# A change to a kernel

A Trainium2 kernel in raw Bass. Each change is traced through the code before it is run; then its result is given, and at the end why.

## The inputs

From the reference program:

~~~python
D_MODEL = 1024
BATCH = 1
SEQ = 1024
DEPTH = 2
GRID_W = 64
CTX_LEN = 256
HEAD_DIM = 64
A_HEADS = (3 * D_MODEL) // (8 * HEAD_DIM)
A_WIDTH = A_HEADS * HEAD_DIM
B_WIDTH = D_MODEL // 4
HYENA_ORDER = 2
C_HEADS = (3 * D_MODEL) // (8 * HEAD_DIM)
C_KV_HEADS = 2
C_WIDTH = C_HEADS * HEAD_DIM
C_KV_WIDTH = C_KV_HEADS * HEAD_DIM
MIX_WIDTH = A_WIDTH + B_WIDTH + C_WIDTH
SPLIT_SIZES = (A_WIDTH, A_WIDTH, A_WIDTH, A_WIDTH, (HYENA_ORDER + 1) * B_WIDTH, B_WIDTH, C_WIDTH, C_KV_WIDTH, C_KV_WIDTH, C_WIDTH)
IN_WIDTH = 4 * A_WIDTH + (HYENA_ORDER + 2) * B_WIDTH + 2 * C_WIDTH + 2 * C_KV_WIDTH
NA_KH = 8
NA_KW = 16
WINDOW = 128
C_BLOCK = 128
ROPE_BASE = 10000.0
HY_EMB = 33
HY_BANDS = (HY_EMB - 1) // 2
HY_FILTER_WIDTH = 64
HY_SHORT = 3
HY_FAST_DECAY = 0.3
HY_SLOW_DECAY = 1.5
HY_TARGET = 1e-2
RMS_EPS = 1e-6
NEG_INF = -1e30
kernel_name = 'hybrid_natten_hyena_swa_prefix_block'
_drawn_inputs = setup_inputs
def setup_inputs(seed: int = 0) -> dict:
    key = jax.random.key(seed)
    ks = jax.random.split(key, 22)
    f32 = jnp.float32
    def nrm(k, shape, s):
        return s * jax.random.normal(k, shape, f32)
    return {
        'x': nrm(ks[0], (BATCH, SEQ, D_MODEL), 1.0),
        'c': nrm(ks[1], (BATCH, D_MODEL), 1.0),
        'ctx': nrm(ks[2], (BATCH, CTX_LEN, D_MODEL), 1.0),
        'c_ctx': nrm(ks[3], (D_MODEL,), 1.0),
        'norm_g': 1.0 + nrm(ks[4], (DEPTH, D_MODEL), 0.02),
        'w_ada': nrm(ks[5], (DEPTH, D_MODEL, 3 * D_MODEL), 0.5 * D_MODEL ** -0.5),
        'b_ada': nrm(ks[6], (DEPTH, 3 * D_MODEL), 0.01),
        'w_in': nrm(ks[7], (DEPTH, D_MODEL, IN_WIDTH), D_MODEL ** -0.5),
        'w_out': nrm(ks[8], (DEPTH, MIX_WIDTH, D_MODEL), MIX_WIDTH ** -0.5),
        'na_rpb': nrm(ks[9], (DEPTH, A_HEADS, 2 * NA_KH - 1, 2 * NA_KW - 1), 0.1),
        'hy_conv_w': nrm(ks[10], (DEPTH, HY_SHORT, (HYENA_ORDER + 1) * B_WIDTH), HY_SHORT ** -0.5),
        'hy_conv_b': nrm(ks[11], (DEPTH, (HYENA_ORDER + 1) * B_WIDTH), 0.01),
        'hy_w1': nrm(ks[12], (DEPTH, HY_EMB, HY_FILTER_WIDTH), 1.0),
        'hy_b1': nrm(ks[13], (DEPTH, HY_FILTER_WIDTH), 0.1),
        'hy_freq1': 1.0 + nrm(ks[14], (DEPTH, HY_FILTER_WIDTH), 0.01),
        'hy_w2': nrm(ks[15], (DEPTH, HY_FILTER_WIDTH, HY_FILTER_WIDTH), HY_FILTER_WIDTH ** -0.5),
        'hy_b2': nrm(ks[16], (DEPTH, HY_FILTER_WIDTH), 0.1),
        'hy_freq2': 1.0 + nrm(ks[17], (DEPTH, HY_FILTER_WIDTH), 0.01),
        'hy_w3': nrm(ks[18], (DEPTH, HY_FILTER_WIDTH, 2 * HYENA_ORDER * B_WIDTH), HY_FILTER_WIDTH ** -0.5),
        'hy_d': nrm(ks[19], (DEPTH, HYENA_ORDER, B_WIDTH), 0.3),
        'sink': nrm(ks[20], (DEPTH, C_HEADS), 1.0),
        'final_g': 1.0 + nrm(ks[21], (D_MODEL,), 0.02),
    }
def setup_inputs(seed=0):
    import zlib
    import numpy as np
    out = dict(_drawn_inputs(seed))
    spreads = {}
    factors = {'ctx': 3.101,
     'norm_g': 4.897,
     'b_ada': 3.219,
     'na_rpb': 53.8,
     'hy_conv_b': 5.076,
     'hy_freq1': 2.859,
     'hy_freq2': 8.0,
     'sink': 8.0,
     'final_g': 7.619}
    for name, (base, spread) in spreads.items():
        noise = np.random.default_rng([zlib.crc32(name.encode()), seed]).standard_normal(out[name].shape)
        drawn = base * np.exp(spread * noise) if base else spread * noise
        out[name] = jnp.asarray(drawn.astype(out[name].dtype))
    for name, factor in factors.items():
        out[name] = (out[name] * factor).astype(out[name].dtype)
    return out
~~~

## The kernel

This version passes the check below. Parts that the changes do not touch are left out, as marked.

~~~python
import math
from contextlib import ExitStack
import numpy as np
import concourse.bass as bass
from concourse import mybir
F32 = mybir.dt.float32
ALU = mybir.AluOpType
ACT = mybir.ActivationFunctionType
P = 128
D = 1024
KC = D // P
SEQ, CTX = 1024, 256
TOK = SEQ + CTX
NT, NTC = SEQ // P, CTX // P
DEPTH = 2
GRID = 64
CH = 256
HD = 64
QSCALE = HD ** -0.5
EPS = 1e-6
NEG = -1e30
LOWEST = -3.0e38
N_ADA, N_PB, N_Q, N_K, N_V, N_G, N_OUT = 24, 6, 6, 4, 4, 8, 8
RING = 4
N_EARLY = 2 * KC
LATE = ([(0, "ada", b) for b in range(N_EARLY, N_ADA)] + [(1, "ada", b) for b in range(N_EARLY)],
        [(1, "ada", b) for b in range(N_EARLY, N_ADA)])
LATE_PER = (2, 1)
LATE_FIRST = len(LATE[0]) - LATE_PER[0] * (N_Q + N_K)
def stream():
    stage = lambda l, name, n: [(l, name, b) for b in range(n)]
    out = []
    for l in range(DEPTH):
        late = list(LATE[l])
        out += stage(l, "pb", N_PB) + stage(l, "g", N_G)
        if l == 0:
            out, late = out + late[:LATE_FIRST], late[LATE_FIRST:]
        for block in stage(l, "q", N_Q) + stage(l, "k", N_K):
            out, late = out + [block] + late[:LATE_PER[l]], late[LATE_PER[l]:]
        out += stage(l, "v", N_V) + stage(l, "out", N_OUT)
    return out
STREAM = stream()
STREAM_AT = {block: i for i, block in enumerate(STREAM)}
assert len(STREAM) % RING == 0 and all(i % 2 == 0 for (_, name, b), i in STREAM_AT.items() if b == 0 and name in ("pb", "out"))
MIX_B, MIX_A, MIX_C = 0, 2, 5
C_HEAD_ORDER = (0, 3, 1, 4, 2, 5)
SLOT_R = (0, 8, 4, 2, 6, 1, 3, 7, 5)
NS_MAIN, NS_CTX = 9, 3
DFT_START = [0, 2, 4, 7, 10, 13, 16, 19, 22]
N_DFT = 25
SQ5, C1, S1 = math.sqrt(0.5), math.cos(math.pi / 8), math.sin(math.pi / 8)
TWO_PI_A, TWO_PI_B = 6.28125, 0.0019340515136718750
TWO_PI_C = 2 * math.pi - TWO_PI_A - TWO_PI_B
ROUND = 12582912.0
def dft_tables():
    p = np.arange(P, dtype=np.float64)
    fwd, inv = [], []
    for slot, r in enumerate(SLOT_R):
        theta = 2 * np.pi * (p[:, None] * r / 2048 + p[:, None] * p[None, :] / P)
        c, s = np.cos(theta), np.sin(theta)
        g = (1.0 if r in (0, 8) else 2.0) / 2048
        fwd += [c, -s] if slot < 2 else [c, s, -s]
        inv += [g * c.T, -g * s.T] if slot < 2 else [g * c.T, g * s.T, -g * s.T]
    pack = lambda m: np.stack(m, 1).astype(np.float32)
    return pack(fwd), pack(inv)
def rope_tables():
    pos = np.arange(SEQ)
    row, col = pos // GRID, pos % GRID
    inv = 10000.0 ** (-np.arange(16) / 16.0)
    cos, sin = np.zeros((P, SEQ)), np.zeros((P, SEQ))
    for d in range(P):
        e = d % HD
        ang = (row if e < 32 else col) * inv[e % 16]
        cos[d] = np.cos(ang)
        sin[d] = np.sin(ang) * (-1 if e % 32 < 16 else 1)
    return cos.astype(np.float32), sin.astype(np.float32)
# ... lines 77 to 106 left out
def build(nc, A):
    ctx = ExitStack()
    with ctx:
        def sb(name, shape):
            return ctx.enter_context(nc.sbuf_tensor(name, shape, F32))
        act_t = sb("act_t", [P, KC, TOK])
        mix = sb("mix", [P, KC, TOK])
        ring = sb("ring", [P, RING, KC, P])
        R_SIZE = 26000
        region = sb("region", [P, R_SIZE])
        ident = sb("ident", [P, P])
        ones = sb("ones", [P, P])
# ... lines 119 to 127 left out
        ps = ctx.enter_context(nc.psum_tensor("ps", [P, 8, 512], F32))
        def view(start, *shape):
            n = int(np.prod(shape))
            assert start + n <= R_SIZE, (start, shape)
            v = region[:, start:start + n]
            if len(shape) == 2:
                v = v.rearrange("p (a b) -> p a b", b=shape[1])
            if len(shape) == 3:
                v = v.rearrange("p (a b c) -> p a b c", b=shape[1], c=shape[2])
            return v
        sq = view(12288, 3, 512)
        rstd = view(1536, TOK)
        spec = view(0, NS_MAIN, 2, CH)
        khat = view(4608, NS_MAIN, 2, CH)
        decay = view(4608, 2 * NT, CH)
        z_tm = view(9216, NT + NTC, CH)
        x1_tm = view(11776, NT + NTC, CH)
        dft_f = view(14336, N_DFT, P)
        dft_i = view(17536, N_DFT, P)
        PAD = TOK + 4
# ... lines 148 to 182 left out
        def sem(name):
            return ctx.enter_context(nc.semaphore(name))
        L2 = range(DEPTH)
        def per_layer(name):
            return [sem(f"{name}{l}") for l in L2]
        consts_in, consts_set, cond_in, silu_ready = sem("consts_in"), sem("consts_set"), sem("cond_in"), sem("silu_ready")
        early_in, early_done = [sem(f"early_in{k}") for k in range(KC)], sem("early_done")
        x_loaded = [sem(f"x_loaded{k}") for k in range(KC)]
        slot_in = [sem(f"slot_in{s}") for s in range(RING)]
        block_done = sem("block_done")
        block_taken = sem("block_taken")
        sq_ready = [sem(f"sq_ready{l}") for l in range(DEPTH + 1)]
        sq_used = [sem(f"sq_used{l}") for l in range(DEPTH + 1)]
        ms_ready, std_ready = sem("ms_ready"), sem("std_ready")
        ada_ready, scaled, h_ready = sem("ada_ready"), per_layer("scaled"), per_layer("h_ready")
        pads_set, dft_in, pc_ready, conv_ready = sem("pads_set"), per_layer("dft_in"), per_layer("pc_ready"), per_layer("conv_ready")
        tp_ready, tp_taken = per_layer("tp_ready"), per_layer("tp_taken")
        fl_in, dec_in, drow_in = per_layer("fl_in"), per_layer("dec_in"), per_layer("drow_in")
        mlp_mm, arg_ready, hid_ready = per_layer("mlp_mm"), per_layer("arg_ready"), per_layer("hid_ready")
        tap_mm, tap_ready, tsq_ready, tsq_used = (per_layer(x) for x in ("tap_mm", "tap_ready", "tsq_ready", "tsq_used"))
        en_ready, rt_ready = per_layer("en_ready"), per_layer("rt_ready")
        bf_ready, x_mm, x_taken, prod_ready = (per_layer(x) for x in ("bf_ready", "x_mm", "x_taken", "prod_ready"))
        y_part, w_mm, w_taken = (per_layer(x) for x in ("y_part", "w_mm", "w_taken"))
# ... lines 206 to 212 left out
        g_mm, g_taken, mix_gated = (per_layer(x) for x in ("g_mm", "g_taken", "mix_gated"))
# ... lines 214 to 220 left out
        def back_tiles(isctx):
            return [(b, NT, NTC) for b in range(2)] if isctx else [(b, t, 4) for b in range(2) for t in (0, 4)]
        class Steps:
            def __init__(self, eng):
                self.eng, self.open, self.at = eng, {}, {}
            def __call__(self, ins, sem=None):
                s = vec_step if sem is None else sem
                self.at[s.name] = self.at.get(s.name, 0) + 1
                ins.then_inc(s, 1)
                self.open[s.name] = (s, self.at[s.name])
            def join(self):
                for s, n in self.open.values():
                    self.eng.wait_ge(s, n)
                self.open = {}
        def ntok(l):
            return TOK if l == 0 else SEQ
        def norm_parts(n):
            return [(0, SEQ), (SEQ, TOK)][:1 if n == SEQ else 2]
        def norm_order(n):
            parts = [(k, t, 512, 6 + t // 512) for k in range(KC) for t in range(0, SEQ, 512)]
            return parts + [(k, SEQ, CTX, 2) for k in range(KC) if n > SEQ]
        def groups(n):
            return [(t, min(512, n - t)) for t in range(0, n, 512)]
        TAKEN = N_PB + N_Q + N_K + N_OUT
        def taken_before(l, stage):
            return l * TAKEN + dict(pb=0, q=N_PB, k=N_PB + N_Q, out=TAKEN - N_OUT, end=TAKEN)[stage]
        def gate_parts(l):
            return [(b, t, w) for b in range(N_G) for t, w in groups(ntok(l))]
        def done_at(l, stage):
            return STREAM_AT[l, stage, 0]
        def fills(l, isctx):
            return (1, 0, 1, 2) if isctx else (2, 3, 1, 3) if l == 0 else (2, 3, 0, 3)
        def time_tiles(l):
            return [(0, 4), (4, 4), (8, 2)] if l == 0 else [(0, 4), (4, 4)]
        def sq_t(i):
            return room[:, 16 + 2 * (i % 2):18 + 2 * (i % 2)].rearrange("p a b -> p (a b)")
        def jobs(l):
            main = [(False, o, NS_MAIN, NT) for o in range(2)]
            return main + ([(True, o, NS_CTX, NTC) for o in range(2)] if l == 0 else [])
        def q_tiles(l):
            near = {0: 0, 1: 0, 6: 4, 7: 4}
            a = [(j, near[j], 4) if j in near else (j, j - 2, 5) for j in range(NT)]
            c = [(j, max(j - 1, 0), 2 if j in (0, NT - 1) else 3) for j in range(NT)]
            x = [(NT + j, 0, 0) for j in range(NTC)] if l == 0 else []
            return [(kind, *where, *tile) for kind, tiles in (("A", a), ("C", c), ("A", x), ("C", x)) for tile in tiles
                    for where in [(MIX_A, None, 0) if kind == "A" else (MIX_C, N_K - 1, 384)]]
        def steps_of(tiles):
            return 2 + sum(2 * (2 if n else 1) + (2 if kind == "C" else 1) for kind, _, _, _, _, _, n in tiles)
        def sinks_of(tiles, units):
            return sum(tiles[k // 2][0] == "C" for k in range(units))
        before = [(0, 0, 0)]
# ... lines 272 to 275 left out
        def chunks(tile):
            first, n = tile[5:]
            return [(i * P, NT + i) for i in range(NTC)] + [(CTX + i * P, first + i) for i in range(n)]
        block = ctx.enter_context(nc.Block())
        @block.sync
        def _(sp):
            for k in range(KC):
                if k >= 2:
                    sp.wait_ge(early_in[k - 2], 16)
                sp.dma_start(early_w[k], A["early"][k]).then_inc(early_in[k], 16)
            for s in range(RING):
                sp.dma_start(ring[:, s].rearrange("p k m -> p (k m)"), A["weights"][s]).then_inc(slot_in[s], 16)
            with sp.Fori(1, len(STREAM) // RING) as i:
                for s in range(RING):
                    sp.wait_ge(block_done, i * RING + (s + 1 - RING))
                    sp.dma_start(ring[:, s].rearrange("p k m -> p (k m)"),
                                 A["weights"][bass.ds(i * RING + s, 1)].rearrange("a p f -> (a p) f")
                                 ).then_inc(slot_in[s], 16)
        @block.gpsimd
        def _(pool):
# ... lines 296 to 305 left out
            for l in L2:
# ... lines 307 to 345 left out
                for h in range(6):
                    for par in range(2):
                        pool.dma_start(t_raw[64 * par:64 * par + 64, h].rearrange("p a b -> p (a b)"),
                                       A["rpb"][l, h, :, 1 - par:15 - par].rearrange("p a b -> p (a b)")
                                       ).then_inc(traw_in[l], 16)
                pool.wait_ge(neg_ready, before[l][0] + 4 * len(q_tiles(l)) + 2 * NT)
                for b in range(2):
                    pool.wait_ge(g_stored[l][b], 16 * (len(gate_parts(l)) // 2))
                for m in range(N_G):
                    if m >= 2:
                        pool.wait_ge(mix_gated[l], m - 1)
                    pool.dma_start(g_in[:, m % 2, 0:ntok(l)], A["gates"][m, :, 0:ntok(l)]).then_inc(g_in_in[l][m % 2], 16)
                if l:
                    pool.wait_ge(x_stored, 16 * KC)
                pool.wait_ge(mix_gated[l], 1)
                for m in range(KC):
                    if m >= 2:
                        pool.wait_ge(block_taken, taken_before(l, "out") + m - 1)
                    pool.dma_start(x_in[:, m % 2], A["x_mid" if l else "x_blocks"][m]).then_inc(xin_in[l][m % 2], 16)
                    if l == 0 and m >= 1:
                        pool.wait_ge(block_taken, taken_before(l, "out") + m)
                        pool.dma_start(A["x_mid"][m - 1], act_t[:, m - 1]).then_inc(x_stored, 16)
                if l == 0:
                    pool.wait_ge(block_taken, taken_before(l, "end"))
                    pool.dma_start(A["x_mid"][KC - 1], act_t[:, KC - 1]).then_inc(x_stored, 16)
            for m in range(KC):
                pool.wait_ge(fin_ready, m + 1)
# ... lines 373 to 376 left out
        def _(pe):
            mm, tr = nc.tensor.matmul, nc.tensor.transpose
            at = [0]
            def over_blocks(n, emit):
                done = 0
                while done < n:
                    turns, base = (n - done) // RING, at[0] // RING
                    if at[0] % RING == 0 and turns >= 2:
                        with pe.Fori(0, turns) as i:
                            for s in range(RING):
                                pe.wait_ge(slot_in[s], (i + (base + 1)) * 16)
                                emit(i * RING + (done + s), s)
                        done += turns * RING
                        at[0] += turns * RING
                    else:
                        s = at[0] % RING
                        pe.wait_ge(slot_in[s], 16 * (base + 1))
                        emit(done, s)
                        done += 1
                        at[0] += 1
            def project(src, n, first_taken, src_ready=None, per_chunk=1):
                def emit(idx, s, parity=None):
                    parity = s % 2 if parity is None else parity
                    if first_taken or not isinstance(idx, int) or idx >= 2:
                        pe.wait_ge(block_taken, idx + (first_taken - 1))
                    for k in range(KC):
                        if src_ready is not None and isinstance(idx, int) and idx == 0:
                            pe.wait_ge(src_ready, (k + 1) * per_chunk)
                        for gi, (t, w) in enumerate(groups(n)):
                            last = mm(ps[:, 3 * parity + gi, 0:w], ring[:, s, k], src[:, k, t:t + w],
                                      start=(k == 0), stop=(k == KC - 1))
                    last.then_inc(block_done, 1)
                return emit
            def sum_of_squares(l, n, first, count):
                for i, (k, t, w, bank) in list(enumerate(norm_order(n)))[first:first + count]:
                    pe.wait_ge(sq_ready[l], i + 1)
                    mm(ps[:, bank, 0:w], ones[:], sq[:, i % 3, 0:w],
                       start=(k == 0), stop=(k == KC - 1)).then_inc(sq_used[l], 1)
            def transform(mats, slot, bank, inverse):
                m0, out = DFT_START[slot], ps[:, bank]
                if slot < 2 and not inverse:
                    mm(out[:, 0:CH], mats[:, m0], spec[:, slot, 0], start=True, stop=True)
                    return mm(out[:, CH:], mats[:, m0 + 1], spec[:, slot, 0], start=True, stop=True)
                if slot < 2:
                    mm(out[:, 0:CH], mats[:, m0], spec[:, slot, 0], start=True, stop=False)
                    return mm(out[:, 0:CH], mats[:, m0 + 1], spec[:, slot, 1], start=False, stop=True)
                plus, minus = (m0 + 2, m0 + 1) if inverse else (m0 + 1, m0 + 2)
                mm(out, mats[:, m0], spec[:, slot].rearrange("p a c -> p (a c)"), start=True, stop=False,
                   skip_group_check=True)
                mm(out[:, 0:CH], mats[:, plus], spec[:, slot, 1], start=False, stop=False, skip_group_check=True)
                return mm(out[:, CH:], mats[:, minus], spec[:, slot, 0], start=False, stop=True, skip_group_check=True)
            def hyena(l, fill):
                net = taps = bf = xn = wn = 0
                for ji, (isctx, o, ns, nt) in enumerate(jobs(l)):
                    if o == 0:
                        pe.wait_ge(fl_in[l], 16 * (4 + isctx))
                        pe.wait_ge(block_taken, taken_before(l, "q"))
                        for gi, (t, w) in enumerate(groups(nt * P)):
                            last = mm(ps[:, gi, 0:w], w12[0:66, 0], feats[0:66, t:t + w], start=True, stop=True)
                        last.then_inc(mlp_mm[l], 1)
                        pe.wait_ge(hid_ready[l], net + 1)
                        for gi, (t, w) in enumerate(groups(nt * P)):
                            last = mm(ps[:, 2 + gi, 0:w], w12[:, 1], mlp[2][:, t:t + w], start=True, stop=True)
                        last.then_inc(mlp_mm[l], 1)
                        net += 2
                        pe.wait_ge(hid_ready[l], net)
                    if isctx and o == 0:
                        pe.wait_ge(yt_taken[l], 4)
                    for i in range(nt):
                        if taps >= 2:
                            pe.wait_ge(tap_ready[l], taps - 1)
                        for e in range(2):
                            t = 2 * i + e
                            last = mm(ps[:, 4 + taps % 2, e * CH:(e + 1) * CH], hid[:, (t % nt) * P:(t % nt + 1) * P],
                                      (w3f if t < nt else w3r)[:, o * CH:(o + 1) * CH], start=True, stop=True)
                        last.then_inc(tap_mm[l], 1)
                        taps += 1
                    for i in range(nt):
                        pe.wait_ge(tsq_ready[l], taps - nt + i + 1)
                        mm(ps[:, 1], ones[:], sq_t(i), start=(i == 0), stop=(i == nt - 1)).then_inc(tsq_used[l], 1)
                    if ji == 0:
                        pe.wait_ge(dft_in[l], 32)
# ... lines 459 to 495 left out
                    def keys(kb, t0, n):
                        if kb is None:
                            return k_fm[:, bass.ds(pr, 1), t0:t0 + n].rearrange("p a b -> p (a b)")
                        return k_fm[:, kb, t0:t0 + n]
# ... lines 500 to 513 left out
                    def transpose_p(k):
                        pe.wait_ge(p_ready, u0 + (k + 1))
                        if k >= 1:
                            pe.wait_ge(pt_dve, u0 + k)
                            pe.wait_ge(pt_act, u0 + k)
                        cs = chunks(tiles[k // 2])
                        half = (len(cs) + 1) // 2
                        for c, (col, _) in enumerate(cs):
                            bank, at_col = (4, c) if c < half else (5, c - half)
                            last = tr(ps[:, bank, at_col * P:(at_col + 1) * P], p_sb[:, k % 2, col:col + P], ident[:])
                        last.then_inc(pt_ready, 1)
# ... lines 525 to 538 left out
                    def transpose_o(w):
                        pe.wait_ge(on_ready, u0 + (2 * w + 2))
                        tr(ps[:, 6 + w % 2, P:2 * P], o_sb[:, w % 2], ident[:]).then_inc(ot_ready, 1)
# ... lines 542 to 551 left out
            def ada_block(bank):
                def emit(idx, s):
                    out = ps[:, bank, 2 * idx:2 * idx + 2] if isinstance(idx, int) else ps[:, bank, bass.ds(idx * 2, 2)]
                    for k in range(KC):
                        last = mm(out, ring[:, s, k], silu_c[:, k], start=(k == 0), stop=(k == KC - 1))
                    last.then_inc(block_done, 1)
                return emit
# ... lines 559 to 561 left out
                def one(i, p):
                    shift = lambda a, n: n if i is None else i * a + n
                    for e in range(each):
                        pos = start + p * each + e
                        s = pos % RING
                        pe.wait_ge(slot_in[s], shift(16 * body * each // RING, 16 * (pos // RING + 1)))
                        if e == 0:
                            emit(shift(body, first + p), s, (first + p) % 2)
                        else:
                            late(shift(body * late_per, ordinal + p * late_per + e - 1), s)
# ... lines 572 to 580 left out
            def gate_filler(l):
                parts, done = gate_parts(l), [0]
                def fill(n):
                    for _ in range(min(n, len(parts) - done[0])):
# ... lines 585 to 595 left out
                        if t + w == ntok(l):
                            last.then_inc(block_done, 1)
                            at[0] += 1
                        else:
                            last.then_inc(g_mm[l], 1)
                return fill
            pe.wait_ge(consts_set, 1)
            pe.wait_ge(silu_ready, 1)
            for l in L2:
                n = ntok(l)
                if l == 0:
                    for part in range(KC):
                        pe.wait_ge(early_in[part], 16)
                        w = early_w[part].rearrange("p (b k m) -> p b k m", b=2, k=KC)
                        for b in range(2):
                            col = 2 * (2 * part + b)
                            for k in range(KC):
                                last = mm(ps[:, 5, col:col + 2], w[:, b, k], silu_c[:, k], start=(k == 0), stop=(k == KC - 1))
                        last.then_inc(early_done, 1)
                        sum_of_squares(l, TOK, 2 * part, 2)
                    sum_of_squares(l, TOK, 2 * KC, KC)
                def to_time(b):
                    pe.wait_ge(conv_ready[l], b + 1)
                    for gi, (t0, w) in enumerate(time_tiles(l)):
                        c = b * len(time_tiles(l)) + gi
                        if c >= 2:
                            pe.wait_ge(tp_taken[l], c - 1)
                        for t in range(t0, t0 + w):
                            col = 1 + t * P + (2 if t >= NT else 0)
                            last = tr(ps[:, 6 + c % 2, (t - t0) * P:(t - t0 + 1) * P], pc_out[:, b % 2, col:col + P], ident[:])
                        last.then_inc(tp_ready[l], 1)
                if l == 0:
                    pe.wait_ge(consts_in, 16 * 6)
                emit = project(act_t, n, taken_before(l, "pb"), h_ready[l], 2)
                def pb_block(idx, s):
                    emit(idx, s)
                    if 1 <= idx <= 4:
                        to_time(idx - 1)
                for b in range(N_PB):
# ... lines 635 to 637 left out
                    at[0] += 1
                pe.wait_ge(tp_taken[l], 4 * len(time_tiles(l)))
                fill = gate_filler(l)
                hyena(l, fill)
                fill(len(gate_parts(l)))
                pe.wait_ge(g_taken[l], len(gate_parts(l)))
                if l == 0:
                    over_blocks(LATE_FIRST, late)
# ... lines 646 to 658 left out
                for t in range(NT + NTC):
                    if t >= 2:
                        pe.wait_ge(v_taken[l], t - 1)
                    for k in range(KC):
                        w = ring[:, slots[k // 2]].rearrange("p k m -> p (k m)")[:, (k % 2) * 512:(k % 2) * 512 + 512]
                        last = mm(ps[:, 6 + t % 2], act_t[:, k, t * P:(t + 1) * P], w, start=(k == 0), stop=(k == KC - 1))
                        if t == NT + NTC - 1 and k % 2:
                            last.then_inc(block_done, 1)
                    if t < NT + NTC - 1:
                        last.then_inc(v_mm[l], 1)
                at[0] += N_V
                pe.wait_ge(v_taken[l], NT + NTC)
                pe.wait_ge(rope_done[l], 1)
                pe.wait_ge(qst_zero, l + 1)
                attention(l)
                emit = project(mix, n, taken_before(l, "out"), mix_gated[l])
                for m in range(N_OUT):
                    over_blocks(1, lambda _, s, m=m: emit(m, s))
                    if m:
                        sum_of_squares(l + 1, n, 2 * m - 2, 2)
                pe.wait_ge(block_taken, taken_before(l, "end"))
                sum_of_squares(l + 1, n, 2 * KC - 2, 2 + KC)
        @block.scalar
        def _(act):
            fn = nc.scalar.activation
            def squares(l, n):
                for i, (k, t, w, _) in enumerate(norm_order(n)):
                    if t == 0 and l == 0:
                        act.wait_ge(x_loaded[k], 16)
                    elif t == 0:
                        act.wait_ge(block_taken, taken_before(l - 1, "out") + k + 1)
                    if i >= 3:
                        act.wait_ge(sq_used[l], i - 2)
                    fn(sq[:, i % 3, 0:w], act_t[:, k, t:t + w], ACT.Square).then_inc(sq_ready[l], 1)
                for c, (t0, t1) in enumerate(norm_parts(n)):
                    act.wait_ge(ms_ready, 2 * l + c + 1)
                    fn(rstd[:, t0:t1], rstd[:, t0:t1], ACT.Sqrt).then_inc(std_ready, 1)
            def attention(l):
                tiles = q_tiles(l)
                base, _, _ = before[l]
                nu = 2 * len(tiles)
                with act.Fori(0, 3) as pr:
                    u0 = pr * nu + base
                    def exps(k):
                        n = CTX + tiles[k // 2][6] * P
                        act.wait_ge(neg_ready, u0 + (k + 1))
                        if k >= 2:
                            act.wait_ge(pt_ready, u0 + (k - 1))
                        fn(p_sb[:, k % 2, 0:n], s_sb[:, k % 2, 0:n], ACT.Exp, bias=stat[:, k % 2:k % 2 + 1],
                           accum_out=stat[:, 8 + k % 4:9 + k % 4]).then_inc(p_ready, 1)
                        if tiles[k // 2][0] == "C":
                            fn(stat[:, 12 + k % 4:13 + k % 4], sink[:, l, bass.ds(pr * 2 + k % 2, 1)], ACT.Exp,
                               bias=stat[:, k % 2:k % 2 + 1]).then_inc(es_ready, 1)
                    def take_pt(k):
                        cs = len(chunks(tiles[k // 2]))
                        half = (cs + 1) // 2
                        act.wait_ge(pt_ready, u0 + (k + 1))
                        if k >= 2:
                            act.wait_ge(o_ready, u0 + (k - 1))
                        fn(pt_sb[:, k % 2, half * P:cs * P], ps[:, 5, 0:(cs - half) * P], ACT.Copy).then_inc(pt_act, 1)
                    exps(0)
                    for k in range(nu):
                        take_pt(k)
                        if k + 1 < nu:
                            exps(k + 1)
            def gate_filler(l):
                parts, done = gate_parts(l), [0]
                def fill(n):
                    for _ in range(min(n, len(parts) - done[0])):
# ... lines 728 to 735 left out
                        elif l:
                            act.wait_ge(g_stored[0][c], 16 * (len(gate_parts(0)) // 2))
                        fn(g_st[:, c % 2, 0:w], ps[:, 6 + c % 2, 0:w], ACT.Silu).then_inc(g_taken[l], 1)
                        act.wait_ge(g_taken[l], c + 1)
                        if l and c == 0:
                            act.wait_ge(mix_gated[0], N_G)
                        act.dma_start(A["gates"][b, :, t:t + w], g_st[:, c % 2, 0:w]).then_inc(g_stored[l][c % 2], 16)
                        done[0] += 1
# ... lines 744 to 747 left out
            for l in L2:
# ... lines 749 to 759 left out
                def pad_block(b):
                    act.wait_ge(block_done, done_at(l, "pb") + b + 1)
                    if b >= 2:
                        act.wait_ge(conv_ready[l], b - 1)
                    src = ps[:, 3 * (b % 2):3 * (b % 2) + 3].rearrange("p a b -> p (a b)")
                    fn(pc_in[:, b % 2, 1:1 + SEQ], src[:, 0:SEQ], ACT.Copy).then_inc(pc_ready[l], 1)
                    if l == 0:
                        fn(pc_in[:, b % 2, SEQ + 3:SEQ + 3 + CTX], src[:, SEQ:TOK], ACT.Copy).then_inc(pc_ready[l], 1)
                def take_tiles(b):
                    dst = z_tm if b < 2 else x1_tm
                    for gi, (t0, w) in enumerate(time_tiles(l)):
                        c = b * len(time_tiles(l)) + gi
                        act.wait_ge(tp_ready[l], c + 1)
                        fn(dst[:, t0:t0 + w, (b % 2) * P:(b % 2 + 1) * P],
                           ps[:, 6 + c % 2, 0:w * P].rearrange("p (a b) -> p a b", b=P), ACT.Copy).then_inc(tp_taken[l], 1)
# ... lines 775 to 781 left out
                for ji, (isctx, o, ns, nt) in enumerate(jobs(l)):
                    at_taps, at_signal, at_slot, at_end = fills(l, isctx)
                    if o == 0:
                        for layer in range(2):
                            act.wait_ge(arg_ready[l], net + 1)
                            dst = mlp[2] if layer == 0 else hid
                            fn(dst[:, 0:nt * P], mlp[0][:, 0:nt * P], ACT.Sin).then_inc(hid_ready[l], 1)
                            net += 1
                    for i in range(nt):
                        act.wait_ge(tap_ready[l], taps + i + 1)
                        if i >= 2:
                            act.wait_ge(tsq_used[l], taps + i - 1)
                        fn(sq_t(i), room[:, 2 * i:2 * i + 2].rearrange("p a b -> p (a b)"), ACT.Square).then_inc(tsq_ready[l], 1)
                    taps += nt
                    act.wait_ge(en_ready[l], ji + 1)
                    fn(k_rt, k_rt, ACT.Sqrt).then_inc(rt_ready[l], 1)
                    fill(at_taps)
                    fill(at_signal)
# ... lines 800 to 809 left out
                for t in range(NT + NTC):
                    if t < NT + NTC - 1:
                        act.wait_ge(v_mm[l], t + 1)
                    else:
                        act.wait_ge(block_done, done_at(l, "v") + N_V)
                    fn(v_tm[:, t], ps[:, 6 + t % 2], ACT.Copy).then_inc(v_taken[l], 1)
                attention(l)
            squares(DEPTH, SEQ)
        @block.vector
        def _(dve):
            v = nc.vector
            step = Steps(dve)
            def tt(out, a, op, b, sem=None):
                step(v.tensor_tensor(out, a, b, op), sem)
            def stt(out, a, c, op, b, sem=None):
                step(v.scalar_tensor_tensor(out=out, in0=a, scalar=c, in1=b, op0=ALU.mult, op1=op), sem)
            def mul(out, a, c, sem=None):
                step(v.tensor_scalar(out, a, c, None, ALU.mult), sem)
            add, sub, mult = ALU.add, ALU.subtract, ALU.mult
            def norm(l, n):
                dve.wait_ge(sq_used[l], len(norm_order(n)))
                srcs = ps[:, 6:8].rearrange("p a b -> p (a b)"), ps[:, 2, 0:CTX]
                for (t0, t1), src in zip(norm_parts(n), srcs):
                    step(v.tensor_scalar(rstd[:, t0:t1], src, 1.0 / D, EPS, mult, add), ms_ready)
                for c, (t0, t1) in enumerate(norm_parts(n)):
                    dve.wait_ge(std_ready, 2 * l + c + 1)
                    step(v.reciprocal(rstd[:, t0:t1], rstd[:, t0:t1]))
                step.join()
            def reduce_arg(n, bank, b, f):
                src = ps[:, bank:bank + 2].rearrange("p a b -> p (a b)")[:, 0:n]
                a, k = mlp[0][:, 0:n], mlp[1][:, 0:n]
                step(v.tensor_scalar(a, src, b, f, add, mult))
                step.join()
                step(v.tensor_scalar(k, a, 1.0 / (2 * math.pi), ROUND, mult, add))
                step.join()
                step(v.tensor_scalar(k, k, ROUND, None, sub))
                for part in (TWO_PI_A, TWO_PI_B, TWO_PI_C):
                    step.join()
                    stt(a, k, -part, add, a)
                step.join()
            def even(src, z):
                tb, tc, te, td = room[:, 0:4], room[:, 4:8], room[:, 24:26], room[:, 26:28]
                tt(tb, src[:, 0:4], add, src[:, 4:8])
# ... lines 853 to 866 left out
                step.join()
            def odd(src, z):
                tp, tm, te = room[:, 0:3], room[:, 3:6], room[:, 6:8]
                tf, to, tg = room[:, 24:26], room[:, 26:28], room[:, 28:30]
# ... lines 871 to 894 left out
            def few(kc, kn, z):
                tt(z[:, 0, 0], kc[:, 0], add, kc[:, 1], bf)
                tt(z[:, 1, 0], kc[:, 0], sub, kc[:, 1], bf)
                mul(z[:, 2, 0], kn[:, 0], 1.0)
                mul(z[:, 2, 1], kn[:, 1], -1.0, bf)
                step.join()
# ... lines 901 to 1055 left out
            def take_ada(l, first, n, bank, col):
                tt(ada[:, l, first:first + n], ps[:, bank, 2 * col:2 * (col + n)].rearrange("p (a b) -> p a b", b=2), add,
                   b_ada[:, l, first:first + n].unsqueeze(2).broadcast_to([P, n, 2]), ada_ready)
                step.join()
            def rope(l):
                dve.wait_ge(rope_in[l], 16)
                for blk in [mix[:, MIX_C + i, 0:SEQ] for i in range(3)] + [k_fm[:, N_K - 1, 0:SEQ]]:
                    step(v.stream_shuffle(rope_t[:, 0], blk, [i ^ 16 for i in range(32)]))
                    step.join()
                    tt(rope_t[:, 1], rope_t[:, 0], mult, rope_cs[:, 1])
                    tt(blk, blk, mult, rope_cs[:, 0])
                    step.join()
                    tt(blk, blk, add, rope_t[:, 1])
                    step.join()
                step(v.memset(stat[:, 31:32], 0.0), rope_done[l])
                step.join()
            def attention(l):
# ... lines 1073 to 1076 left out
                def has_sink(k):
                    return tiles[k // 2][0] == "C"
                with dve.Fori(0, 3) as pr:
# ... lines 1080 to 1082 left out
                    def chain(ins):
                        ins.then_inc(unit_step, 1)
                        own[0] += 1
                    def join():
                        dve.wait_ge(unit_step, pr * per + (steps + own[0]))
                    def sinks_made(units):
                        dve.wait_ge(es_ready, pr * sinks_of(tiles, nu) + (sinks + sinks_of(tiles, units)))
                    def q_block(w):
                        _, qb, _, _, j, _, _ = tiles[w]
                        return mix[:, bass.ds(pr + qb, 1), j * P:(j + 1) * P].rearrange("p a b -> p (a b)")
                    def stage_q(w):
                        if w >= 2:
                            dve.wait_ge(s_ready, u0 + (2 * w - 2))
                        for par in range(2):
                            v.tensor_scalar(q_st[64 * par:64 * par + 64, w % 2, par], q_block(w)[64 * par:64 * par + 64],
                                            QSCALE, None, mult).then_inc(qst_ready, 1)
                    def softmax_in(k):
# ... lines 1100 to 1122 left out
                        else:
                            join()
                            v.tensor_scalar(stat[:, k % 2:k % 2 + 1], c, -1.0, None, mult).then_inc(neg_ready, 1)
                    def take_pt(k):
                        half = (len(chunks(tiles[k // 2])) + 1) // 2
                        dve.wait_ge(pt_ready, u0 + (k + 1))
                        if k >= 2:
                            dve.wait_ge(o_ready, u0 + (k - 1))
                        v.tensor_copy(pt_sb[:, k % 2, 0:half * P], ps[:, 4, 0:half * P]).then_inc(pt_dve, 1)
                    def divide(w):
# ... lines 1133 to 1144 left out
                        for par in range(2):
                            v.tensor_scalar(o_sb[:, w % 2, par * HD:(par + 1) * HD], ps[:, 6 + w % 2, par * HD:(par + 1) * HD],
                                            stat[:, 18 + par:19 + par], None, mult).then_inc(on_ready, 1)
                    def take_o(w):
                        dve.wait_ge(ot_ready, w0 + (w + 1))
                        v.tensor_scalar(q_block(w), ps[:, 6 + w % 2, P:2 * P], 1.0, None, mult).then_inc(ot_taken, 1)
                    stage_q(0)
                    stage_q(1)
# ... lines 1153 to 1167 left out
                        if k >= 3 and k % 2:
                            take_o(k // 2 - 1)
                    divide(nw - 1)
                    take_o(nw - 1)
                    assert own[0] == per
            bf = None
            for l in L2:
                n = ntok(l)
                if l == 0:
                    dve.wait_ge(consts_in, 16 * 6)
                    dve.wait_ge(early_done, KC)
                    take_ada(0, 0, N_EARLY, 5, 0)
                step(v.scalar_tensor_tensor(out=mod_a[:], in0=ada[:, l, KC:2 * KC], scalar=1.0,
                                            in1=norm_g[:, l].unsqueeze(2).broadcast_to([P, KC, 2]), op0=add, op1=mult))
                norm(l, TOK)
                if l:
                    dve.wait_ge(x_stored, 16 * KC)
                for k in range(KC):
                    for c, (t0, t1) in enumerate(((0, SEQ), (SEQ, TOK))):
# ... lines 1187 to 1190 left out
                for b in range(N_PB):
                    dve.wait_ge(pc_ready[l], (b + 1) * (2 if l == 0 else 1))
                    if b >= 2:
                        dve.wait_ge(tp_ready[l], len(time_tiles(l)) * min(b - 1, 4))
                    x, y = pc_in[:, b % 2], pc_out[:, b % 2]
                    cw = [conv_w[:, l, b, i:i + 1] for i in range(4)]
# ... lines 1197 to 1208 left out
                for dst, first, stage, count, width in ((mix, MIX_A, "q", N_Q, n), (k_fm, 0, "k", N_K, TOK)):
# ... lines 1210 to 1212 left out
                    def take(i, b):
                        shift = lambda a, x: x if i is None else i * a + x
                        dve.wait_ge(block_done, shift(2 * apart, at[b] + 1))
                        src = ps[:, 3 * (b % 2):3 * (b % 2) + 3].rearrange("p a b -> p (a b)")
                        to = dst[:, first + b] if i is None else \
                            dst[:, bass.ds(i * 2 + (first + b), 1)].rearrange("p a b -> p (a b)")
                        v.tensor_scalar(to[:, 0:width], src[:, 0:width], 1.0, None, mult).then_inc(block_taken, 1)
                    if looped:
                        with dve.Fori(0, count // 2) as i:
# ... lines 1222 to 1229 left out
                else:
                    take_ada(1, N_EARLY, N_ADA - N_EARLY, 7, 0)
                dve.wait_ge(block_taken, taken_before(l, "out"))
                rope(l)
                dve.wait_ge(masks_in[l], 16 * 3)
# ... lines 1235 to 1240 left out
                step.join()
                for m in range(KC):
                    dve.wait_ge(block_done, done_at(l, "out") + m + 1)
                    dve.wait_ge(xin_in[l][m % 2], 16 * (m // 2 + 1))
                    src = ps[:, 3 * (m % 2):3 * (m % 2) + 3].rearrange("p a b -> p (a b)")
                    if l == 0:
                        stt(act_t[:, m, SEQ:TOK], src[:, SEQ:TOK], ada[:, l, 2 * KC + m, 1:2], add, x_in[:, m % 2, SEQ:TOK])
                    v.scalar_tensor_tensor(out=act_t[:, m, 0:SEQ], in0=src[:, 0:SEQ], scalar=ada[:, l, 2 * KC + m, 0:1],
                                           in1=x_in[:, m % 2, 0:SEQ], op0=mult, op1=add).then_inc(block_taken, 1)
                step.join()
            norm(DEPTH, SEQ)
            for m in range(KC):
                if m >= 2:
                    dve.wait_ge(fin_out[m % 2], 16 * (m // 2))
                stt(fin[:, m % 2], act_t[:, m, 0:SEQ], norm_g[:, DEPTH, m:m + 1], mult, rstd[:, 0:SEQ], fin_ready)
def lay_out(i):
    f = np.float32
    i = {k: np.asarray(v, f) for k, v in i.items()}
    o = {}
# ... lines 1260 to 1310 left out
def kernel(**inputs):
    import concourse.bacc as bacc
    from concourse.bass_utils import run_bass_kernel_spmd
    arrays = lay_out(inputs)
    nc = bacc.Bacc("TRN2", target_bir_lowering=False, num_devices=1)
    aps = {k: nc.dram_tensor(f"in_{k}", v.shape, F32, kind="ExternalInput").ap() for k, v in arrays.items()}
    aps["x_mid"] = nc.dram_tensor("x_mid", (KC, P, TOK), F32, kind="Internal").ap()
    aps["gates"] = nc.dram_tensor("gates", (N_G, P, TOK), F32, kind="Internal").ap()
    aps["out"] = nc.dram_tensor("out_fm", (KC, P, SEQ), F32, kind="ExternalOutput").ap()
    build(nc, aps)
    r = run_bass_kernel_spmd(nc, [{f"in_{k}": v for k, v in arrays.items()}], core_ids=[0])
    return np.ascontiguousarray(r.results[0]["out_fm"].reshape(D, SEQ).T)[None]
~~~

## The check

Each version is built for the chip and then run in the instruction-level simulator with its race detector on. The run must end, and the outputs must be finite and agree with the reference within bounds. A version can fail by a data race, a semaphore race, a deadlock, NaN or inf, wrong values, a read of memory that it has not written, or a refusal by the build. The simulator fills memory that was never written with NaN and refuses most reads of bytes that still belong to an earlier tile.

## Change 1, to the kernel above

~~~diff
--- before.py
+++ after.py
@@ -135,7 +135,8 @@
             if len(shape) == 3:
                 v = v.rearrange("p (a b c) -> p a b c", b=shape[1], c=shape[2])
             return v
-        sq = view(12288, 3, 512)
+        sq = view(9216, 2, TOK)
+        sq_sum = view(11776, TOK)
         rstd = view(1536, TOK)
         spec = view(0, NS_MAIN, 2, CH)
         khat = view(4608, NS_MAIN, 2, CH)
@@ -193,7 +194,7 @@
         block_taken = sem("block_taken")
         sq_ready = [sem(f"sq_ready{l}") for l in range(DEPTH + 1)]
         sq_used = [sem(f"sq_used{l}") for l in range(DEPTH + 1)]
-        ms_ready, std_ready = sem("ms_ready"), sem("std_ready")
+        ms_mm, ms_ready, std_ready = sem("ms_mm"), sem("ms_ready"), sem("std_ready")
         ada_ready, scaled, h_ready = sem("ada_ready"), per_layer("scaled"), per_layer("h_ready")
         pads_set, dft_in, pc_ready, conv_ready = sem("pads_set"), per_layer("dft_in"), per_layer("pc_ready"), per_layer("conv_ready")
         tp_ready, tp_taken = per_layer("tp_ready"), per_layer("tp_taken")
@@ -236,9 +237,6 @@
             return TOK if l == 0 else SEQ
         def norm_parts(n):
             return [(0, SEQ), (SEQ, TOK)][:1 if n == SEQ else 2]
-        def norm_order(n):
-            parts = [(k, t, 512, 6 + t // 512) for k in range(KC) for t in range(0, SEQ, 512)]
-            return parts + [(k, SEQ, CTX, 2) for k in range(KC) if n > SEQ]
         def groups(n):
             return [(t, min(512, n - t)) for t in range(0, n, 512)]
         TAKEN = N_PB + N_Q + N_K + N_OUT
@@ -400,18 +398,18 @@
                     if first_taken or not isinstance(idx, int) or idx >= 2:
                         pe.wait_ge(block_taken, idx + (first_taken - 1))
                     for k in range(KC):
-                        if src_ready is not None and isinstance(idx, int) and idx == 0:
+                        if src_ready is not None and (idx == 0 if isinstance(idx, int) else s == 0):
                             pe.wait_ge(src_ready, (k + 1) * per_chunk)
                         for gi, (t, w) in enumerate(groups(n)):
                             last = mm(ps[:, 3 * parity + gi, 0:w], ring[:, s, k], src[:, k, t:t + w],
                                       start=(k == 0), stop=(k == KC - 1))
                     last.then_inc(block_done, 1)
                 return emit
-            def sum_of_squares(l, n, first, count):
-                for i, (k, t, w, bank) in list(enumerate(norm_order(n)))[first:first + count]:
-                    pe.wait_ge(sq_ready[l], i + 1)
-                    mm(ps[:, bank, 0:w], ones[:], sq[:, i % 3, 0:w],
-                       start=(k == 0), stop=(k == KC - 1)).then_inc(sq_used[l], 1)
+            def sum_of_squares(l, n):
+                pe.wait_ge(sq_used[l], KC - 1)
+                for gi, (t, w) in enumerate(groups(n)):
+                    last = mm(ps[:, gi, 0:w], ones[:], sq_sum[:, t:t + w], start=True, stop=True)
+                last.then_inc(ms_mm, 1)
             def transform(mats, slot, bank, inverse):
                 m0, out = DFT_START[slot], ps[:, bank]
                 if slot < 2 and not inverse:
@@ -612,8 +610,7 @@
                             for k in range(KC):
                                 last = mm(ps[:, 5, col:col + 2], w[:, b, k], silu_c[:, k], start=(k == 0), stop=(k == KC - 1))
                         last.then_inc(early_done, 1)
-                        sum_of_squares(l, TOK, 2 * part, 2)
-                    sum_of_squares(l, TOK, 2 * KC, KC)
+                sum_of_squares(l, TOK)
                 def to_time(b):
                     pe.wait_ge(conv_ready[l], b + 1)
                     for gi, (t0, w) in enumerate(time_tiles(l)):
@@ -671,25 +668,20 @@
                 pe.wait_ge(rope_done[l], 1)
                 pe.wait_ge(qst_zero, l + 1)
                 attention(l)
-                emit = project(mix, n, taken_before(l, "out"), mix_gated[l])
-                for m in range(N_OUT):
-                    over_blocks(1, lambda _, s, m=m: emit(m, s))
-                    if m:
-                        sum_of_squares(l + 1, n, 2 * m - 2, 2)
-                pe.wait_ge(block_taken, taken_before(l, "end"))
-                sum_of_squares(l + 1, n, 2 * KC - 2, 2 + KC)
+                over_blocks(N_OUT, project(mix, n, taken_before(l, "out"), mix_gated[l]))
+            sum_of_squares(DEPTH, SEQ)
         @block.scalar
         def _(act):
             fn = nc.scalar.activation
             def squares(l, n):
-                for i, (k, t, w, _) in enumerate(norm_order(n)):
-                    if t == 0 and l == 0:
+                for k in range(KC):
+                    if l == 0:
                         act.wait_ge(x_loaded[k], 16)
-                    elif t == 0:
+                    else:
                         act.wait_ge(block_taken, taken_before(l - 1, "out") + k + 1)
-                    if i >= 3:
-                        act.wait_ge(sq_used[l], i - 2)
-                    fn(sq[:, i % 3, 0:w], act_t[:, k, t:t + w], ACT.Square).then_inc(sq_ready[l], 1)
+                    if k >= 3:
+                        act.wait_ge(sq_used[l], k - 2)
+                    fn(sq[:, k % 2, 0:n] if k else sq_sum[:, 0:n], act_t[:, k, 0:n], ACT.Square).then_inc(sq_ready[l], 1)
                 for c, (t0, t1) in enumerate(norm_parts(n)):
                     act.wait_ge(ms_ready, 2 * l + c + 1)
                     fn(rstd[:, t0:t1], rstd[:, t0:t1], ACT.Sqrt).then_inc(std_ready, 1)
@@ -826,11 +818,15 @@
             def mul(out, a, c, sem=None):
                 step(v.tensor_scalar(out, a, c, None, ALU.mult), sem)
             add, sub, mult = ALU.add, ALU.subtract, ALU.mult
+            def add_squares(l, n, k):
+                dve.wait_ge(sq_ready[l], k + 1)
+                tt(sq_sum[:, 0:n], sq_sum[:, 0:n], add, sq[:, k % 2, 0:n], sq_used[l])
+                step.join()
             def norm(l, n):
-                dve.wait_ge(sq_used[l], len(norm_order(n)))
-                srcs = ps[:, 6:8].rearrange("p a b -> p (a b)"), ps[:, 2, 0:CTX]
-                for (t0, t1), src in zip(norm_parts(n), srcs):
-                    step(v.tensor_scalar(rstd[:, t0:t1], src, 1.0 / D, EPS, mult, add), ms_ready)
+                dve.wait_ge(ms_mm, l + 1)
+                src = ps[:, 0:3].rearrange("p a b -> p (a b)")
+                for t0, t1 in norm_parts(n):
+                    step(v.tensor_scalar(rstd[:, t0:t1], src[:, t0:t1], 1.0 / D, EPS, mult, add), ms_ready)
                 for c, (t0, t1) in enumerate(norm_parts(n)):
                     dve.wait_ge(std_ready, 2 * l + c + 1)
                     step(v.reciprocal(rstd[:, t0:t1], rstd[:, t0:t1]))
@@ -1174,6 +1170,8 @@
             for l in L2:
                 n = ntok(l)
                 if l == 0:
+                    for k in range(1, KC):
+                        add_squares(l, n, k)
                     dve.wait_ge(consts_in, 16 * 6)
                     dve.wait_ge(early_done, KC)
                     take_ada(0, 0, N_EARLY, 5, 0)
@@ -1247,7 +1245,9 @@
                         stt(act_t[:, m, SEQ:TOK], src[:, SEQ:TOK], ada[:, l, 2 * KC + m, 1:2], add, x_in[:, m % 2, SEQ:TOK])
                     v.scalar_tensor_tensor(out=act_t[:, m, 0:SEQ], in0=src[:, 0:SEQ], scalar=ada[:, l, 2 * KC + m, 0:1],
                                            in1=x_in[:, m % 2, 0:SEQ], op0=mult, op1=add).then_inc(block_taken, 1)
-                step.join()
+                    if m > 1:
+                        add_squares(l + 1, n, m - 1)
+                add_squares(l + 1, n, KC - 1)
             norm(DEPTH, SEQ)
             for m in range(KC):
                 if m >= 2:
~~~

### Trace

1. Hunks in order.
 - Views: `sq` moves from 12288 (3 slots of 512) to 9216 (2 slots of TOK); new `sq_sum` at 11776, TOK long.
 - Semaphores: new `ms_mm`.
 - `norm_order` is removed.
 - `project.emit`: the `src_ready` wait also fires for a loop index when `s == 0`.
 - `sum_of_squares(l, n)`: one ones-matmul per group of `sq_sum` into banks 0, 1, 2; waits `sq_used[l]`, increments `ms_mm`.
 - PE layer 0: the interleaved calls go; `sum_of_squares(l, n)` now stands at the top of every layer.
 - PE layer end: the out stage becomes one `over_blocks(N_OUT, ...)`; after both layers `sum_of_squares(DEPTH, SEQ)`.
 - ACT `squares`: one square per chunk k, k = 0 into `sq_sum`, the others into `sq[:, k % 2]`.
 - DVE: new `add_squares`; `norm` reads banks 0 to 2; calls are added before layer 0's norm and inside the out loop.

2. Space. `sq` is 2·1280 = 2560 floats, 9216 to 11776. `sq_sum` is 11776 to 13056, inside R_SIZE 26000. `rstd` is 1536 to 2816, so it is disjoint. `z_tm` (9216 to 11776) and `x1_tm` (11776 to 14336) share these bytes, but they are filled after `h_ready` and the pb blocks, hence after the norm. The views of `early_w`, `x_in`, `g_in` and `fin` stand in omitted lines, so an overlap with them cannot be judged.

3. Slot reuse in `squares`. k = 0 writes `sq_sum`, k = 1 slot 1, k = 2 slot 0, k = 3 slot 1. Does k = 3 overwrite an unread square? It waits `sq_used[l]` at 1, which add 1 raises, and add 1 read slot 1. k = 7 waits for 5, and add 5 read slot 1. Add k waits `sq_ready` at k + 1, which for add 1 covers both k = 0 and k = 1. Each add joins before the next rewrites `sq_sum`. The accounting holds.

4. Could the out loop deadlock? DVE at m = 2 takes block 2 and then runs add 1, which needs ACT's k = 1 and thus `block_taken` at out + 2, raised by m = 0 and 1. At m = 7 it runs add 6, and after the loop add 7, which needs out + 8. Every count is raised before the wait. Layer 0 has `x_loaded` in front instead of `block_taken`. No cycle appears.

5. The out stage as a hardware loop. Layer 0's out starts at stream position 6+8+24+10+4 = 52, layer 1's at 60+14+18+4 = 96; both are multiples of 4. So `turns` is 2, and idx = 4i + s with s = 0 first. With i = 0, s = 0 the new condition waits `mix_gated[l]` at 1 to 8 across the chunks; with i = 1 the same counts already stand. Blocks s = 1 to 3 follow it on the PE. The `block_taken` wait is idx + first − 1, as with integer indices, and parity s % 2 equals m % 2 on the DVE. This is sound.

6. Layer 0's norm. n is TOK, and `groups(1280)` gives (0,512), (512,512), (1024,256) into banks 0, 1, 2. `sq_used[0]` reaches 7 before the matmuls, `ms_mm` becomes 1, and `norm(0, TOK)` waits for 1. Its `src` flattens banks 0 to 2, so columns 1024 to 1279 are bank 2, columns 0 to 255. The early ada blocks use bank 5. All three banks are written. The next pb block overwrites bank 0 only after `h_ready`, which follows the norm's reads.

7. Layer 1's norm. Which n does the PE use? The PE loop sets `n = ntok(l)`, and `ntok(1)` is SEQ = 1024. So `sum_of_squares(1, 1024)` issues `groups(1024)` = (0,512), (512,512): banks 0 and 1 only. The removed code made layer 1's sums at the end of layer 0 with `sum_of_squares(l + 1, n, ...)`, where n was TOK; moving the call into the next iteration changes n.

8. Does the DVE need the missing part? `norm(l, TOK)` is unconditional, and `norm_parts(TOK)` is (0,1024), (1024,1280). Its second instruction reads `src[:, 1024:1280]`, that is bank 2, columns 0 to 255. The adds for layer 1 run with layer 0's n = TOK, so the context sums do lie in `sq_sum`, but no matmul takes them to PSUM. Whether ACT's call uses TOK is on an omitted line; it cannot alter this.

9. What lies in bank 2? The last writer is layer 0's out projection with parity 0, block m = 6: its third group (1024, 256) wrote `ps[:, 2, 0:256]`. Those are signed projection values of the context tokens. They are written and ordered, so neither a never-written read nor a race comes first: DVE took block 6 after `block_done`, and no PE write to bank 2 follows before `h_ready`.

10. Follow the value. `tensor_scalar(..., 1.0 / D, EPS, mult, add)` gives value/1024 + 1e-6. A projection of mixed-sign activations with random-sign weights is negative in about half the elements, and any value below about −0.001 stays negative after the EPS. ACT then runs `ACT.Sqrt` on `rstd[:, 1024:1280]`. The Trainium skill does not give Sqrt's result for negative input; mathematically it is NaN. Many of 128·256 elements are affected, so this meets every schedule.

11. Does it reach the output? The chunk loop in layer 1 covers `((0, SEQ), (SEQ, TOK))`, though its body is omitted. Layer 1's k blocks are taken with width TOK, and v runs over `NT + NTC` tiles, so context keys and values derive from `act_t[:, :, 1024:1280]`. Main tiles attend to them through `chunks`, which begins with the context tiles.

12. Remaining places. `sum_of_squares(2, SEQ)` and `norm(2, SEQ)` agree, waiting `ms_mm` at 3. At layer 1's entry, banks 0 and 1 are free: `sq_used[1]` = 7 follows the reads of blocks 6 and 7. `std_ready` counts are 2, 2 and 1, as in `2 * l + c + 1`. The operands are legal: each matmul covers at most 512 columns of one bank, and the DVE takes one PSUM input.

13. Weighed up: the certain fault is layer 1's context mean square, left unsummed because the PE uses n = SEQ while the DVE norm uses TOK. Negative stale projections should enter Sqrt, so NaN is forecast ahead of merely wrong finite values; an overlap in the unseen views remains a lesser possibility.

Verdict before the run: it produces NaN or inf (chance of passing: 3 in 100).

### Result

The version passed the check.

## Why change 1 passed

A near version failed with a data race:

~~~text
RaceCondition: Single-core race (core 0)
WRITE(mix) without proper synchronization with prior op READ(mix) which is PE instruction #2776, but this WRITE is only synchronized with PE instructions through #2773.
Prior Instruction I-3159 :  PE Matmult out=[dt.float32@ps_set+1024:[[4096, 128], [1, 256]]] in=[dt.float32@mix_set+1024:[[10240, 128], [1, 256]], dt.float32@ring_set:[[4096, 128], [1, 128]]] start_tensor_calc=True stop_tensor_calc=False tile_size=(128, 128) tile_position=(0, 0) 
[cut]
~~~

From that version to this one:

~~~diff
--- before.py
+++ after.py
@@ -399,5 +399,5 @@
                         pe.wait_ge(block_taken, idx + (first_taken - 1))
                     for k in range(KC):
-                        if src_ready is not None and isinstance(idx, int) and idx == 0:
+                        if src_ready is not None and (idx == 0 if isinstance(idx, int) else s == 0):
                             pe.wait_ge(src_ready, (k + 1) * per_chunk)
                         for gi, (t, w) in enumerate(groups(n)):
~~~

The place most easily broken is the out stage. `over_blocks(N_OUT, project(mix, n, taken_before(l, "out"), mix_gated[l]))` begins at stream position 52 in layer 0 and 96 in layer 1. Both are multiples of `RING`, so two turns go into `pe.Fori` and `idx` is no integer. The near version's `isinstance(idx, int) and idx == 0` is then never true, and every PE wait on `mix_gated[l]` in this stage vanishes. This version's `else s == 0` puts them back: the first block waits for 1 to 8, chunk by chunk, and later blocks follow those waits on the PE. The second turn's waits are already met.

The near version's message fits. The prior read is a matmul from `mix_set+1024` into `ps_set+1024`, 256 columns wide, with start set: chunk 0, tokens from 1024, bank 2, `ring` slot 0. That is the 256-wide group of layer 0's block for `s == 0`. The unordered writer is likely the gating that raises `mix_gated`; the visible message names no writer. The rule comes from the message: a write to `mix` must be ordered with the earlier PE read.

The norm holds as well: `sum_of_squares(l, TOK)` fills banks 0, 1 and 2 in both layers, and `norm(l, TOK)` reads them after `ms_mm` reaches `l + 1`.

The trace in hindsight. Step 1 misread the added PE call as `sum_of_squares(l, n)`; the diff prints `sum_of_squares(l, TOK)`. Step 7 built on that, taking `n = ntok(1)` = 1024 and two groups, without going back to the added line. With TOK, `groups(1280)` gives (0,512), (512,512), (1024,256) in layer 1 too, so the third matmul overwrites bank 2 with the context sums. Step 8's claim that no matmul takes the context sums to PSUM, and steps 9, 10 and 13, fall with it: the missing matmul exists, and the stale block-6 projection is gone before `src[:, 1024:1280]` is read, so the negative input to Sqrt does not arise from it. Step 11's path from the context tokens to the main tiles is true; only the bad value that it was to carry is absent. Rereading the argument in the diff would have shown this before the run. Step 5 was right, and it holds the risk that the near version's run exposed: positions 52 and 96, two turns, and the wait restored by `s == 0`.

To carry over. When unrolled blocks move into a hardware loop, check that every wait guarded by an integer index still fires on the loop's first block. Before resting a fault on a call's argument, read that argument again in the diff.
